# A change to a kernel

A Trainium2 kernel in raw Bass. Each change is traced through the code before it is run; then its result is given, and at the end why.

## The inputs

From the reference program:

~~~python
D_MODEL = 1024
BATCH = 1
SEQ = 512
DEPTH = 1
EPS = 1e-6
MLA_HEADS = 8
QK_NOPE = 64
QK_ROPE = 32
QK_HEAD = QK_NOPE + QK_ROPE
V_HEAD = 64
Q_LORA = 256
KV_LORA = 128
ROPE_THETA = 10000.0
Q_BLOCK = 128
RWKV_HEADS = 8
RWKV_HEAD = 64
RWKV_DIM = RWKV_HEADS * RWKV_HEAD
DECAY_LORA = 64
AAA_LORA = 64
GATE_LORA = 128
GN_EPS = 64e-5
PEER_HEADS = 8
N_KEYS = 128
N_EXPERTS = N_KEYS * N_KEYS
D_KEY = 256
HALF_KEY = D_KEY // 2
TOPK_HALF = 16
TOPK = 16
PEER_BLOCK = 64
N_BRANCH = 2
MLA_IN = Q_LORA + KV_LORA + QK_ROPE
RWKV_IN = 3 * RWKV_DIM + DECAY_LORA + AAA_LORA + GATE_LORA
GATE_IN = N_BRANCH * D_MODEL
IN_DIM = MLA_IN + RWKV_IN + GATE_IN
N_MOD = 6
N_MEM = 256
BLOCK = 128
FOX_HEADS = 8
FOX_HD = 64
SWA_HEADS = 8
SWA_KV_HEADS = 2
SWA_HD = 64
WINDOW = 128
MEM_HEADS = 4
MEM_HD = 128
N_BRANCH_2 = 3
N_EXPERTS_2 = N_KEYS * N_KEYS
PEER_QD = 256
PEER_TOPK = 16
PEER_CHUNK = 128
NEG_INF = -1e30
FOX_W = FOX_HEADS * FOX_HD
SWA_W = SWA_HEADS * SWA_HD
def setup_inputs(seed=0):
    out = dict(first_inputs(seed))
    for name, value in second_inputs(seed + 1).items():
        if name != "x":
            out[name + "_2"] = value
    return out
def setup_inputs(seed=0):
    import zlib
    import numpy as np
    out = dict(_drawn_inputs(seed))
    spreads = {}
    factors = {'norm_mix': 4.233,
     'q_a_norm': 8.0,
     'w_uq': 3.4,
     'kv_a_norm': 8.0,
     'q_norm': 8.0,
     'k_norm': 8.0,
     'w_decay_up': 25.36,
     'w_aaa_up': 3.107,
     'aaa_base': 5.052,
     'k_k': 63.072,
     'k_a': 6.852,
     'r_k': 3.221,
     'ln_x_w': 62.384,
     'ln_x_b': 64.0,
     'norm_ffn': 33.328,
     'norm1_g_2': 6.217,
     'b_gate_2': 64.0,
     'fox_q_g_2': 35.367,
     'fox_k_g_2': 34.523,
     'swa_q_g_2': 31.282,
     'swa_k_g_2': 30.807,
     'swa_sinks_2': 40.504,
     'mem_norm_g_2': 8.0,
     'mem_q_g_2': 21.927,
     'mem_k_g_2': 25.319,
     'norm2_g_2': 64.0,
     'decay_base': 3.85,
     'w_query': 2.755,
     'sub_keys1': 2.858,
     'sub_keys2': 2.8,
     'expert_down': 3.497,
     'expert_up': 2.895}
    for name, (base, spread) in spreads.items():
        noise = np.random.default_rng([zlib.crc32(name.encode()), seed]).standard_normal(out[name].shape)
        drawn = base * np.exp(spread * noise) if base else spread * noise
        out[name] = jnp.asarray(drawn.astype(out[name].dtype))
    for name, factor in factors.items():
        out[name] = (out[name] * factor).astype(out[name].dtype)
    return out
~~~

## The kernel

This version passes the check below. Parts that the changes do not touch are left out, as marked.

~~~python
import numpy as np
import concourse.bass as bass
from concourse import mybir
from contextlib import ExitStack
F32 = mybir.dt.float32
F32R = mybir.dt.float32r
U32 = mybir.dt.uint32
I32 = mybir.dt.int32
ALU = mybir.AluOpType
ACT = mybir.ActivationFunctionType
AX = mybir.AxisListType.X
ds = bass.ds
P = 128
S = 512
D = 1024
TT = S // P
DC = D // P
# ... lines 18 to 25 left out
Z_QA, Z_KV, Z_R, Z_K, Z_V, Z_WA, Z_GD, Z_GATE, Z_ROPE, Z_N = 0, 2, 3, 7, 11, 15, 16, 17, 33, 34
# ... lines 27 to 29 left out
NMEM = 256
Y_FQ, Y_FK, Y_FV, Y_SQ, Y_SKV, Y_MQ, Y_FF, Y_GATE, Y_N = 0, 4, 8, 12, 16, 18, 22, 23, 47
# ... lines 32 to 34 left out
class Chain:
# ... lines 36 to 48 left out
    def announce(self, ins, sem, count):
        ins.then_inc(sem, 1)
        self.eng.wait_ge(sem, count)
# ... lines 52 to 57 left out
    def ps(self, name, shape=(P, 512), dt=F32):
# ... lines 59 to 72 left out
def opening_stage(nc, k, columns, norm_gain, loads, xT, x_in, ccol, w_ada, bcol, mod, groups, sc, gain, rstd):
    with ExitStack() as stack:
        r = Room(nc, stack, "ada")
        sig, mean = r.sb("sig", [P, DC]), r.sb("mean", [P, S])
        sq = [r.sb(f"sq{u}", [P, S]) for u in range(2)]
        w = [r.sb(f"w{u}", [P, DC, 512]) for u in range(groups)]
        acc = [[r.sb(f"acc{u}{v}", [P, 512]) for v in range(2)] for u in range(2)]
        ps, ss = r.ps("ps"), r.ps("ss")
# ... lines 81 to 83 left out
        w_ready = [r.sem(f"w_ready{u}") for u in range(groups)]
        with nc.Block() as block:
            @block.sync
            def _(sp):
                sp.dma_start(columns[0], columns[1]).then_inc(columns_in, 16)
                for n in range(groups):
                    sp.dma_start(w[n][:], w_ada[n]).then_inc(w_ready[n], 16)
# ... lines 91 to 119 left out
            def _(dve):
# ... lines 121 to 124 left out
                for n in range(groups):
                    dve.wait_ge(w_ready[n], 16)
# ... lines 127 to 149 left out
BENT_AT = GROUP
WEIGH_AT = GROUP + 1
DIAG_AT = WEIGH_AT
UP_AT = DIAG_AT + 1
AHEAD = BUFS - UP_AT
BEATS = SLOTS + UP_AT + 6
# ... lines 156 to 161 stand in the diff
class Gather:
    def __init__(self, r, k, xT, layers, pairs):
        self.k, self.xT, self.layers = k, xT, layers
        self.hrow, self.sums = r.sb("hrow", [P, TT, D]), r.sb("sums", [P, D])
        self.pair = pairs + [r.sb(f"pair{u}", [P, 2 * D])[:] for u in range(len(pairs), BUFS)]
        self.diag = [r.sb(f"diag{u}", [P, BAND]) for u in range(DIAGS)]
# ... lines 168 to 170 left out
        self.chosen, self.dotted, self.bent_made, self.weighed, self.diag_made, self.added, self.kept, self.turned, self.moved = r.sem(
            "chosen", "dotted", "bent_made", "weighed", "diag_made", "added", "kept", "turned", "moved")
        self.landed = [r.sem(f"landed{u}") for u in range(BUFS)]
# ... lines 174 to 178 left out
    def pool(self, pool, n):
        for m in range(0 if n == 0 else n + AHEAD, n + AHEAD + 1):
            if m < SLOTS:
# ... lines 182 to 186 left out
                pool.indirect_dma_start(self.pair[m % BUFS], None, self.layers[t // TT][0],
                                        bass.IndirectOffsetOnAxis(ap=self.expert[:, t % TT, s:s + 1], axis=0)).then_inc(self.landed[m % BUFS], 16)
    def settle(self, pool):
        for u in range(BUFS):
            pool.wait_ge(self.landed[u], 16 * len(range(u, SLOTS, BUFS)))
        pool.dma_reset()
    def pe(self, pe, n):
        m = n - UP_AT
        if 0 <= m < SLOTS:
            t, s = divmod(m, NJ)
            pe.wait_ge(self.diag_made, m + 1)
            if s == 0 and t:
                pe.wait_ge(self.kept, 2 * t)
# ... lines 200 to 206 left out
        for u in range(2):
            t = self.tile_end(n, 2 + 2 * u)
            if t is not None:
                pe.wait_ge(self.kept, 2 * t + u + 1)
# ... lines 211 to 215 left out
    def act(self, act, n):
# ... lines 217 to 230 left out
        if t is not None:
# ... lines 232 to 234 left out
            for u in range(2):
                act.activation(self.sums[:, u * 512:(u + 1) * 512], self.acc[u][:], ACT.Copy).then_inc(self.kept, 1)
    def dve(self, dve, n):
# ... lines 238 to 243 left out
        if n < SLOTS:
            t, s = divmod(n, NJ)
            down = self.pair[n % BUFS][:, 0:D]
            dve.wait_ge(self.landed[n % BUFS], 16 * (n // BUFS) + 16)
# ... lines 248 to 268 left out
class Beats:
    def __init__(self, gather=None, first=0, last=0):
        self.gather, self.first, self.count = gather, first, last - first
    def over(self, points):
        self.points = points
        return self
    def at(self, i):
        return range(self.first + i * self.count // self.points, self.first + (i + 1) * self.count // self.points)
# ... lines 277 to 285 left out
    def pool(self, pool):
        for n in range(self.first, self.first + self.count):
# ... lines 288 to 294 left out
class AdaBeside:
    def __init__(self, r, k, w_ada, bcol, mod, first, sc):
        self.k, self.w_ada, self.bcol, self.mod, self.first, self.sc = k, w_ada, bcol, mod, first, sc
# ... lines 298 to 300 left out
        self.ps = r.ps("ps_ada")
        self.summed, self.used, self.product_ready = r.sem("ada_summed", "ada_used", "ada_product")
        self.w_ready = [r.sem(f"ada_in{h}") for h in range(2)]
    def load(self, sp, i, h):
        sp.wait_ge(self.used, 2 * i + h + 1)
        src = self.w_ada[self.first:, :, h * DC // 2:(h + 1) * DC // 2]
        sp.dma_start(self.w[h][:], src[ds(i, 1)].rearrange("a p c n -> (a p) c n")).then_inc(self.w_ready[h], 16)
    def sums(self, dve, i, q):
        w, acc = self.w[q // 2], self.acc
        if q % 2 == 0:
            dve.wait_ge(self.w_ready[q // 2], 16 * i + 16)
# ... lines 312 to 330 left out
def norm_stage(nc, name, k, src, chunks, width, gain, dst, shift=None, tokens=S, beats=None, fetch=None):
    beats = (beats or Beats()).over(2)
    with ExitStack() as stack:
# ... lines 334 to 337 left out
        with nc.Block(no_gpsimd_drain=True) as block:
# ... lines 339 to 354 left out
            def _(pe):
                for c in range(chunks):
                    pe.wait_ge(sq_ready, c + 1)
                    last = pe.matmul(ss[:, 0:tokens], k.ones[:], sq[:, c, :], start=c == 0, stop=c == chunks - 1)
# ... lines 359 to 362 left out
            def _(dve):
# ... lines 364 to 366 left out
                dve.tensor_scalar(mean[:], ss[:, 0:tokens], 1.0 / width, EPS, ALU.mult, ALU.add).then_inc(mean_ready, 1)
# ... lines 368 to 375 left out
def project_stage(nc, name, k, w_dram, act_in, kc, chunks, dst, tokens=S, add=None, ada=None, beats=None, normed=None):
    hosting = beats is not None
    beats = (beats or Beats()).over(chunks)
    with ExitStack() as stack:
        r = Room(nc, stack, name)
        hhi, hlo = (r.sb("hhi", [P, kc, tokens], F32R), r.sb("hlo", [P, kc, tokens], F32R))
        raw, whi, wlo = [[r.sb(f"{n}{u}", [P, kc, P], dt) for u in range(2)] for n, dt in (("raw", F32), ("whi", F32R), ("wlo", F32R))]
        ps = [r.ps(f"ps{u}") for u in range(4)]
        scaled, h_hi, h_lo, w_hi, split, made, used = r.sem("scaled", "h_hi", "h_lo", "w_hi", "split", "made", "used")
        w_ready = [r.sem(f"w_ready{u}") for u in range(2)]
# ... lines 386 to 395 left out
        with nc.Block() as block:
# ... lines 397 to 400 left out
            def _(sp):
                def body(n, q, i):
                    sp.wait_ge(split, n + 1)
                    src = w_dram[n] if isinstance(n, int) else w_dram[ds(n, 1)].rearrange("a p c e -> (a p) c e")
                    sp.dma_start(raw[q % 2][:], src).then_inc(w_ready[q % 2], 16)
# ... lines 406 to 409 left out
            def _(act):
                def body(n, q, i):
                    act.wait_ge(w_ready[q % 2], 8 * n + 16 - 8 * (q % 2))
                    act.wait_ge(made, n + 1)
                    act.activation(whi[q % 2][:], raw[q % 2][:], ACT.Copy).then_inc(w_hi, 1)
                for c in range(kc):
                    if normed:
                        act.wait_ge(scaled, c + 1)
                        act.activation(hhi[:, c, :], act_in[:, c, :], ACT.Identity, bias=normed[3][:, c:c + 1]).then_inc(h_hi, 1)
                    else:
                        act.activation(hhi[:, c, :], act_in[:, c, :], ACT.Copy).then_inc(h_hi, 1)
# ... lines 421 to 429 left out
            def _(pe):
                def body(n, q, i):
                    pe.wait_ge(split, n + 3)
                    pe.wait_ge(used, n + 1)
                    out = ps[q][:, 0:tokens]
                    for c in range(kc):
# ... lines 436 to 438 left out
                        last = pe.matmul(out, lo, hhi[:, c, :], start=False, stop=c == kc - 1)
                    last.then_inc(made, 1)
# ... lines 441 to 444 left out
                pe.sem_inc(made, 2)
                if beside:
                    pe.sem_inc(beside.product_ready, 1)
                pe.wait_ge(h_lo, kc)
                loop(pe, body)
            @block.vector
            def _(dve):
# ... lines 452 to 454 left out
                def body(n, q, i):
# ... lines 456 to 461 left out
                    dve.wait_ge(made, n + 3)
                    got = ps[q][:, 0:tokens]
# ... lines 464 to 473 left out
                def scale(c):
                    src, gain, rstd, _ = normed
                    dve.scalar_tensor_tensor(act_in[:, c, :], src[:, c, :], gain[:, c:c + 1], rstd[:], ALU.mult, ALU.mult).then_inc(scaled, 1)
# ... lines 477 to 479 left out
                for c in range(kc):
                    if normed and c + 2 < kc:
                        scale(c + 2)
                    dve.wait_ge(h_hi, c + 1)
                    if normed:
                        ins = dve.scalar_tensor_tensor(hlo[:, c, :], act_in[:, c, :], normed[3][:, c:c + 1], hhi[:, c, :].bitcast(F32), ALU.add, ALU.subtract)
                    else:
                        ins = dve.tensor_tensor(hlo[:, c, :], act_in[:, c, :], hhi[:, c, :].bitcast(F32), ALU.subtract)
                    ins.then_inc(h_lo, 1)
                split_w(0, 0)
# ... lines 490 to 497 stand in the diff
        ps = [r.ps(f"ps{u}") for u in range(4)]
        made, used = r.sem("made", "used")
        w_ready = [r.sem(f"w_ready{u}") for u in range(WEIGHT_TILES)]
        with nc.Block(no_gpsimd_drain=True) as block:
            @block.gpsimd
            def _(pool):
                beats.pool(pool)
            @block.sync
            def _(sp):
                for n in range(1, chunks):
# ... lines 508 to 513 stand in the diff
                    beats.act(act, n)
            @block.tensor
# ... lines 516 to 522 stand in the diff
                        pe.wait_ge(used, n - 3)
                    for c in range(kc):
                        last = pe.matmul(ps[n % 4][:, 0:tokens], w[n % WEIGHT_TILES][:, c, :], act_in[:, c, :], start=c == 0, stop=c == kc - 1)
                    last.then_inc(made, 1)
                    beats.pe(pe, n)
            @block.vector
            def _(dve):
                for n in range(chunks):
                    beats.dve(dve, n)
                    dve.wait_ge(made, n + 1)
                    got = ps[n % 4][:, 0:tokens]
# ... lines 534 to 539 left out
WEIGHT_TILES = 5
def latent_norms_stage(nc, k, jobs, loads, landed):
    with ExitStack() as stack:
        r = Room(nc, stack, "nl")
        whole = sum(src.shape[1] for src, _, _ in jobs)
        sq, mean, rstd = r.sb("sq", [P, whole, S]), r.sb("mean", [P, 2, S]), r.sb("rstd", [P, 2, S])
        ss = [r.ps(f"ss{u}") for u in range(2)]
        sq_ready, ss_ready, mean_ready, root_ready, chain = r.sem("sq_ready", "ss_ready", "mean_ready", "root_ready", "chain")
        with nc.Block() as block:
            @block.sync
            def _(sp):
                for dst, src in loads:
                    sp.dma_start(dst, src).then_inc(landed, 16)
# ... lines 553 to 583 left out
def mla_heads_stage(nc, k, z, g, cq, ckv, held, landed, count, qT, kT, v_tp, spare):
    with ExitStack() as stack:
# ... lines 586 to 594 left out
        ps = [r.ps(f"ps{u}") for u in range(4)]
        pt = [r.ps(f"pt{u}") for u in range(2)]
        made, taken, sums, roots, heads, turned, turned_used, reduced, sines, chain = r.sem(
            "made", "taken", "sums", "roots", "heads", "turned", "turned_used", "reduced", "sines", "chain")
# ... lines 599 to 603 left out
        with nc.Block() as block:
            @block.tensor
            def _(pe):
                pe.wait_ge(landed, 16 * count)
                for t in range(TT):
# ... lines 609 to 616 left out
                    pe.transpose(pt[0][:, 0:P], z[:, Z_ROPE, tok], k.ident[:]).then_inc(made, 1)
# ... lines 618 to 637 left out
            def _(dve):
                link = Chain(dve, chain)
                dve.wait_ge(landed, 16 * count)
# ... lines 641 to 653 left out
                for t in range(TT):
                    dve.wait_ge(made, t + 1)
# ... lines 656 to 703 left out
def attention_stage(nc, name, k, items, heads, vdim, oT, sunk_from=None, sinks=None, sunk_T=None, sunk_loads=(), loads=(), saves=(), beats=None, spare=(), fetch=None,
# ... lines 705 to 717 left out
    beats = (beats or Beats()).over(N + 4)
    with ExitStack() as stack:
# ... lines 720 to 724 left out
        ps = [r.ps(f"ps{u}") for u in range(SC)]
# ... lines 726 to 731 left out
        with nc.Block(no_gpsimd_drain=True) as block:
# ... lines 733 to 790 left out
            def _(act):
                if loads:
                    act.wait_ge(loaded, 16 * len(loads))
                for step in range(N + 4):
                    if step < N:
# ... lines 796 to 801 left out
                        if sunken(n):
# ... lines 803 to 805 left out
                            act.activation(esink[:, n:n + 1], sinks[:, h:h + 1], ACT.Exp,
                                           bias=nmax[:, n:n + 1]).then_inc(sunk, 1)
# ... lines 808 to 815 left out
            def _(dve):
# ... lines 817 to 820 left out
                def peak(n):
                    bias, w, h = items[n][2], width[n], items[n][4]
# ... lines 823 to 853 left out
    def __init__(self, heads, bias, values, lands, dst, sinks=None, rows=None, whole=False, apart=False):
        self.heads, self.bias, self.values, self.lands, self.dst, self.sinks = heads, bias, values, lands, dst, sinks
        self.rows, self.whole, self.apart = rows, whole, apart
        self.count, self.width = len(heads), heads[0][1].shape[-1]
        self.wide = self.count * self.width
def pair_attention_stage(nc, name, k, items, beats, spare, late_from, loads=(), late_loads=(), sink_loads=(), saves=(), fetch=None):
# ... lines 860 to 863 left out
    beats = beats.over(N + 4)
# ... lines 865 to 870 left out
        ps, pt = r.ps("ps", (P, 2, 512)), [r.ps(f"pt{u}") for u in range(2)]
# ... lines 872 to 875 left out
        cols = lambda n: slice(at[n], at[n + 1])
# ... lines 877 to 1009 left out
def rwkv_prepare_stage(nc, k, z, g, cols, hT, KKd, Rd, rk, sgate, dend, vT, kkT, bT, kdT, bonus):
    with ExitStack() as stack:
# ... lines 1012 to 1020 left out
        ps = [r.ps(f"ps{u}") for u in range(8)]
# ... lines 1022 to 1028 left out
        chunks = lambda ap: ap.rearrange("p m (c n) -> p (m c) n", n=CH)
        with nc.Block() as block:
# ... lines 1031 to 1080 left out
            def _(act):
# ... lines 1082 to 1084 left out
                for m in range(8):
                    act.wait_ge(products, m + 1)
                    dst, base = (ld, cols("decay_base")) if m < 4 else (a, cols("aaa_base"))
                    act.activation(dst[:, m % 4, :], ps[m][:], ACT.Sigmoid, bias=base[:, m % 4:m % 4 + 1]).then_inc(gated, 1)
# ... lines 1089 to 1157 left out
class SolveBuffers:
    def __init__(self, r, spare):
# ... lines 1160 to 1165 left out
        one = lambda n, shape: [r.sb(f"{n}{u}", shape)[:] for u in range(2)]
# ... lines 1167 to 1190 left out
def rwkv_solve_stage(nc, k, g, KKd, Rd, Bd, Kd, kkT, bT, kdT, vT, dend, y, spare, state):
    with ExitStack() as stack:
# ... lines 1193 to 1197 left out
        loaded, made, by_dve, by_act, decays_made, ready = r.sem("loaded", "made", "by_dve", "by_act", "decays_made", "ready")
# ... lines 1199 to 1206 left out
        with nc.Block() as block:
# ... lines 1208 to 1212 left out
            def _(pool):
                pool.wait_ge(loaded, 32)
                pool.tensor_tensor(decays[:], bcast(ident[:], RP * S // CH, 1), bcast(dend[:], CH, 2), ALU.mult).then_inc(decays_made, 1)
            @block.tensor
            def _(pe):
                seen = {True: 0, False: 0}
                def after(*jobs):
                    for job in jobs:
                        act_takes, count = taken[job]
                        if count > seen[act_takes]:
                            pe.wait_ge(by_act if act_takes else by_dve, count)
                            seen[act_takes] = count
                pe.wait_ge(ready, 1)
                for n, (step, u, part) in enumerate(order):
# ... lines 1227 to 1321 left out
                    last.then_inc(made, 1)
            @block.scalar
            def _(act):
                for n, (step, u, part) in enumerate(order):
                    if step not in BY_ACT:
                        continue
                    s, hs = u % 2, slice(4 * part, 4 * part + 4)
                    act.wait_ge(made, n + 1)
# ... lines 1330 to 1342 left out
            def _(dve):
# ... lines 1344 to 1350 left out
                for n, (step, u, part) in enumerate(order):
                    if step in BY_ACT:
                        continue
                    s, hs = u % 2, slice(4 * part, 4 * part + 4)
                    full = bank[n % 8][:, 0:RP * CH].rearrange("p (h n) -> p h n", n=CH)
                    dve.wait_ge(made, n + 1)
# ... lines 1357 to 1386 left out
def rwkv_finish_stage(nc, k, g, y, v_tp, bonus, sgate, oT, bufs):
    with ExitStack() as stack:
        r = Room(nc, stack, "rfin")
        lnw, lnb, wg = r.sb("lnw", [P, S]), r.sb("lnb", [P, S]), r.sb("wg", [P, S])
        mean, var, root = [r.sb(n, [P, TT * RH]) for n in ("mean", "var", "root")]
        sq = r.sb("sq", [P, TT * RH, RN])
        ps = [r.ps(f"ps{u}") for u in range(8)]
        loaded, gates, vars_, roots, rows, turned, chain = r.sem("loaded", "gates", "vars", "roots", "rows", "turned", "chain")
        with nc.Block() as block:
            @block.sync
            def _(sp):
                sp.dma_start(lnw[:], g["ln_x_w"].to_broadcast([P, S])).then_inc(loaded, 16)
                sp.dma_start(lnb[:], g["ln_x_b"].to_broadcast([P, S])).then_inc(loaded, 16)
                sp.dma_start(wg[:], g["w_gate_up"]).then_inc(loaded, 16)
            @block.tensor
            def _(pe):
                pe.wait_ge(loaded, 48)
                for t in range(TT):
                    pe.matmul(ps[t][:], sgate[:, t * P:(t + 1) * P], wg[:], start=True, stop=True).then_inc(gates, 1)
# ... lines 1406 to 1418 left out
            def _(dve):
# ... lines 1420 to 1435 left out
                s4 = sq[:].rearrange("p (t m o) n -> p t m o n", m=RP, o=2)
                b4 = bonus[:].rearrange("p t (m o) -> p t m o", o=2)
                for t in range(TT):
                    ins = dve.tensor_tensor(s4[:, t], v4[:, :, t], bcast(b4[:, t], RN, 3), ALU.mult)
                link(ins)
                link(dve.tensor_tensor(yg, yg, sq[:], ALU.add))
# ... lines 1442 to 1448 stand in the diff
        r = Room(nc, stack, name)
        w = [[r.sb(f"w{i}_{u}", [P, kc, P]) for u in range(2)] for i in range(nb)]
        part = r.sb("part", [P, nb, tokens])
# ... lines 1452 to 1457 stand in the diff
                beats.pool(pool)
            @block.sync
# ... lines 1460 to 1468 stand in the diff
            def _(act):
                for m in range(DC if squashes else 0):
                    for i in range(nb):
                        gate = z[:, gate0 + i * DC + m, :]
                        extra = {} if bias is None else {"bias": bias[:, i * DC + m:i * DC + m + 1]}
                        act.activation(gate, gate, ACT.Sigmoid, **extra).then_inc(squashed, 1)
                for dst, src, func in kept:
                    act.activation(dst, src, func)
                for n in range(nb * DC):
                    beats.act(act, n)
            @block.tensor
# ... lines 1480 to 1491 stand in the diff
            def _(dve):
                link = Chain(dve, chain)
                for m in range(DC):
                    for i in range(nb):
                        if squashes:
                            dve.wait_ge(squashed, nb * m + i + 1)
                        dve.wait_ge(made, nb * m + i + 1)
                        n = nb * m + i
                        dve.tensor_tensor(part[:, i, :], ps[n % 5][:, 0:tokens], z[:, gate0 + i * DC + m, :], ALU.mult).then_inc(taken, 1)
# ... lines 1501 to 1512 left out
class Choice:
# ... lines 1514 to 1525 left out
        self.ps = [r.ps(f"scores{u}") for u in range(2)]
# ... lines 1527 to 1556 left out
    def piece(self, dve, link, j, t, i):
# ... lines 1558 to 1568 left out
        elif i == LISTED:
            v4 = v[:].rearrange("p (h s) n -> p h s n", s=2)
            one, two = v4[:, :, 0, :], v4[:, :, 1, :]
            dve.tensor_tensor(cand[:, :, 0:MID], one[:, :, 0:1].to_broadcast([P, PH, K16]), two, ALU.add)
            dve.tensor_tensor(cand[:, :, LAST:PAIRS], one[:, :, 8:K16], two[:, :, 0:1].to_broadcast([P, PH, 8]), ALU.add)
            link(dve.tensor_tensor(cand[:, :, MID:LAST].rearrange("p h (a b) -> p h a b", b=8),
                                   bcast(one[:, :, 1:8], 8, 3), bcast(two[:, :, 0:8], 7, 2), ALU.add))
# ... lines 1576 to 1610 left out
def choose_stage(nc, name, k, g, gather, qT, keys_in, keys_of, tiles, beats, saves):
    beats = beats.over(PIECES * len(tiles))
# ... lines 1613 to 1647 left out
def query_stage(nc, name, k, g, gather, w_dram, hT, qT, tokens, keys_in, keys_of, tiles, rows, beats, later, first, load=None):
    chunks = 2 * PH
    W = 3
    rest = chunks + 1 + PIECES - LISTED
    beats, later = beats.over(rest), later.over(max(PIECES * (len(tiles) - 1), 1))
    t0, at0 = tiles[0]
    with ExitStack() as stack:
# ... lines 1655 to 1657 left out
        ps = [r.ps(f"ps{u}") for u in range(2)]
        pt = r.ps("pt")
        made, used, h_turned, h_kept = r.sem("made", "used", "h_turned", "h_kept")
        w_ready = [r.sem(f"w_ready{u}") for u in range(W)]
# ... lines 1662 to 1664 left out
        with nc.Block(no_gpsimd_drain=True) as block:
# ... lines 1666 to 1670 left out
            def _(sp):
                for n in range(1, chunks):
                    if n >= W:
                        sp.wait_ge(made, n - W + 1)
                    sp.dma_start(w[n % W][:], w_dram[n]).then_inc(w_ready[n % W], 16)
                    if n == W - 1:
                        choice.load(sp)
                if load:
                    sp.wait_ge(made, chunks)
# ... lines 1680 to 1683 left out
            def _(pe):
                for n in range(chunks):
                    if n == 0:
                        pe.wait_ge(first.landed, 16 * first.count)
                    else:
                        pe.wait_ge(w_ready[n % W], 16 * (n // W) + 16 * (n % W > 0))
# ... lines 1690 to 1693 left out
                    last.then_inc(made, 1)
# ... lines 1695 to 1730 left out
            def _(dve):
                link = Chain(dve, choice.chain)
                for n in range(chunks):
                    dve.wait_ge(made, n + 1)
                    dve.tensor_copy(qT[:, n, :], ps[n % 2][:, 0:tokens]).then_inc(used, 1)
# ... lines 1736 to 1748 left out
    beats = beats.over(1)
# ... lines 1750 to 1763 left out
def head_norm_stage(nc, name, row_pick, chunks, tokens=S, beats=None, forget=None, spare=None):
    N = len(chunks)
    beats = (beats or Beats()).over(2 * N)
    with ExitStack() as stack:
# ... lines 1768 to 1772 left out
        mean, ps = r.ps("mean"), [r.ps(f"ps{u}") for u in range(4)]
        loaded, ones_ready, squared, summed, mean_ready, rooted, inverted, spread, done, chain = r.sem(
            "loaded", "ones_ready", "squared", "summed", "mean_ready", "rooted", "inverted", "spread", "done", "chain")
        with nc.Block(no_gpsimd_drain=True) as block:
# ... lines 1777 to 1798 left out
            def _(pe):
                pe.wait_ge(ones_ready, 1)
                for n, (_, _, width, _, _) in enumerate(chunks):
                    pe.wait_ge(squared, n + 1)
                    pe.matmul(mean[0:2 * N, 0:tokens], ones[width][:, 2 * (N - n):2 * (2 * N - n)], sq[n % 2][:],
# ... lines 1804 to 1807 left out
                for n in range(N):
                    if n >= 4:
                        pe.wait_ge(done, n - 3)
                    pe.matmul(ps[n % 4][:, 0:tokens], pick[:, n, :], rstd[:], start=True, stop=True).then_inc(spread, 1)
                    beats.pe(pe, N + n)
            @block.vector
            def _(dve):
# ... lines 1815 to 1833 left out
                dve.tensor_scalar(rstd[:], mean[0:2 * N, 0:tokens], EPS, None, ALU.add).then_inc(mean_ready, 1)
                dve.wait_ge(rooted, 1)
                dve.reciprocal(rstd[:], rstd[:]).then_inc(inverted, 1)
                for n in range(N):
                    chunk, dst = chunks[n][0], chunks[n][4]
                    dve.wait_ge(spread, n + 1)
                    dve.scalar_tensor_tensor(dst, chunk, gains[:, n:n + 1], ps[n % 4][:, 0:tokens], ALU.mult, ALU.mult).then_inc(done, 1)
                    beats.dve(dve, N + n)
def turn_stage(nc, name, k, units, beats=None):
    beats = (beats or Beats()).over(len(units))
# ... lines 1844 to 1870 left out
class Forget:
    def __init__(self, r, z, bias, fq, fk, low, last_sum, cols):
        self.z, self.bias, self.fq, self.fk, self.low, self.last_sum, self.cols = z, bias, fq, fk, low, last_sum, cols
        self.tokens = cols.stop - cols.start
        self.v, self.least, self.mag, self.c, self.ones = [r.sb(n, [FH, self.tokens]) for n in ("v", "least", "mag", "c", "ones")]
        self.raised, self.absed, self.logged, self.summed, self.filled, self.moved, self.chain = r.sem(
            "raised", "absed", "logged", "summed", "filled", "moved", "forget_chain")
    def act(self, act):
# ... lines 1879 to 1883 left out
        act.activation(self.mag[:], self.mag[:], ACT.Ln, bias=1.0).then_inc(self.logged, 1)
    def dve_first(self, dve):
        self.link = link = Chain(dve, self.chain)
        dve.memset(self.ones[:], 1.0)
        link.announce(dve.tensor_scalar(self.v[:], self.z[0:FH, Y_FF, :], self.bias, None, ALU.add), self.raised, 1)
# ... lines 1889 to 1891 left out
    def dve_last(self, dve):
# ... lines 1893 to 1899 left out
        dve.tensor_copy(self.last_sum[:], c[:, self.tokens - 1:self.tokens]).then_inc(self.summed, 1)
# ... lines 1901 to 1904 left out
            sp.dma_start(self.fk[64 * (h % 2) + 1:64 * (h % 2) + 2, h // 2, :], self.low[h:h + 1, 0:self.cols.stop]).then_inc(self.moved, 16)
            sp.dma_start(self.fq[64 * (h % 2):64 * (h % 2) + 1, h // 2, :], self.c[h:h + 1, :]).then_inc(self.moved, 16)
        sp.wait_ge(self.moved, 2 * 16 * FH)
HALF = S // 2
HTILES = TT // 2
def tiles_of(chunk):
    return [chunk[:, t * P:(t + 1) * P] for t in range(chunk.shape[-1] // P)]
# ... lines 1912 to 1918 stand in the diff
class Past:
    def __init__(self, nc, r):
        self.fox_k = nc.dram_tensor("fox_k_scratch", [P, 4, HALF], F32, kind="Internal").ap()
        self.swa_k = nc.dram_tensor("swa_k_scratch", [P, HALF], F32, kind="Internal").ap()
        self.v = nc.dram_tensor("v_scratch", [P, 5, HTILES, P], F32, kind="Internal").ap()
        self.low, self.last_sum = r.sb("low", [FH, S]), r.sb("last_sum", [FH, 1])
def second_mixer(nc, k, ins, cols, past, xT, hT, room, memory, half, beats, first_tile):
    own = lambda stage: f"{stage}h{half}"
    now = slice(half * HALF, (half + 1) * HALF)
    other = slice((1 - half) * HALF, (2 - half) * HALF)
    first = half * HTILES
    here = lambda t: slice((t - first) * P, (t - first + 1) * P)
    x, h = xT[:, :, now], hT[:, :, now]
    norm_stage(nc, own("n3"), k, x, DC, D, cols("norm1_g_2"), h, tokens=HALF, beats=beats["n3"],
               fetch=lambda sp: first_tile.fetch(sp, ins["w_in_2"]))
    z, gates = room[:, 0:Y_GATE, :], room[:, 0:3 * DC, :]
    foxT, swaT, memT = hT[:, 0:4, other], hT[:, 4:8, other], room[:, 3 * DC:3 * DC + 4, :]
    project_beside_stage(nc, own("p2"), ins["w_in_2"], h, DC, Y_GATE, z, HALF, beats["p2"], first_tile)
    with ExitStack() as parts:
        a = Room(nc, parts, own("parts"))
# ... lines 1939 to 1944 left out
        fq, fk = a.sb("fq", [66, FH // 2, HALF]), a.sb("fk", [66, FH // 2, now.stop])
        with ExitStack() as rates:
            forget = Forget(Room(nc, rates, own("forget")), z, cols("b_forget")[0:FH], fq[:], fk[:], past.low, past.last_sum, now)
            head_norm_stage(nc, own("hn"), ins["row_pick"], heads, tokens=HALF, beats=beats["hn"], forget=forget,
                            spare=room[:, Y_GATE:, :].rearrange("p a n -> p (a n)"))
        tiles = range(first, first + HTILES)
        turn_stage(nc, own("vt"), k, [(tiles_of(z[:, Y_FV + i, :]), v[:, i, first:first + HTILES]) for i in range(4)]
                   + [(tiles_of(z[:, Y_SKV + 1, :]), v[:, 4, first:first + HTILES])], beats=beats["vt"])
        with ExitStack() as fox:
            a = Room(nc, fox, own("fox"))
            lanes = lambda o: slice(o * 64, o * 64 + 2)
            items = []
            both = lambda ap, count: bcast(ap, count, 1)
# ... lines 1958 to 1967 left out
            kept = [(fox_k[:, :, 0:HALF], past.fox_k), (swa_k[:, 0:HALF], past.swa_k), (v[:, :, 0:HTILES, :], past.v)]
# ... lines 1969 to 1977 left out
            mkv = z[:, Y_FK:Y_SQ, :]
            for c in range(GH // 2):
                for t in tiles:
                    pair = [(z[:, Y_MQ + head, here(t)], mkv[:, head, :], None) for head in (2 * c, 2 * c + 1)]
                    items.append(Item(pair, None, [[mkv[:, 4 + head, j * P:(j + 1) * P] for j in range(2)] for head in (2 * c, 2 * c + 1)],
                                      [(slice(0, P), o) for o in range(2)], memT[:, 2 * c:2 * c + 2, here(t)], whole=True))
            spare = [room[:, c:c + 2, :].rearrange("p a n -> p (a n)") for c in (Y_SKV, Y_FF, 3 * DC + 4, 3 * DC + 6)]
            pair_attention_stage(nc, own("foxa"), k, items, beats["attention"], spare, late_from, late_loads=[(mkv, memory)],
# ... lines 1986 to 1994 stand in the diff
               fetch=lambda sp: first_tile.fetch(sp, ins["w_peer_q"]))
MIXER_LENGTHS = {"n3": 2, "p2": 40, "hn": 15, "vt": 0, "attention": 52, "pg": 42, "mg": 21, "po": 12, "n4": 2,
                 "choose": 67}
FIRST_LENGTHS = {"choose1": 56, "mn": 7, "mp": 14, "mh": 14, "mt": 4, "mg": 15, "po": 13, "n2": 6, "query": 82, "choose": 55}
def experts_and_second_mixer(nc, r, k, ins, cols, xT, hT, mod, gain, room, pairs, first_tile):
    layers = [(ins["experts1"], ACT.Gelu_apprx_tanh, mod[:, 5 * DC:6 * DC]), (ins["experts2"], ACT.Gelu, None)]
    memory = nc.dram_tensor("memory_scratch", [P, 8, NMEM], F32, kind="Internal").ap()
# ... lines 2002 to 2006 left out
    beats = shared_out(gather, 0, half_done, FIRST_LENGTHS)
    early, late = slice(0, HALF), slice(HALF, S)
    gates, qT, mkv = room[:, 0:2 * DC, :], room[:, 2 * DC:2 * DC + 2 * PH, :], room[:, 2 * DC:3 * DC, :]
    mT = hT[:, :, early]
    query_stage(nc, "c0", k, ins, gather, ins["w_query"], hT[:, :, early], qT, HALF, ins["keys1"], keys_of_first, [(0, 0), (1, P)], [(0, 0), (1, P)],
                Beats(), beats["choose1"], first_tile, load=(mT, ins["memT"].rearrange("(c p) t -> p c t", p=P)))
    with ExitStack() as stack:
        m = Room(nc, stack, "mem")
        mv, stored = m.sb("mv", [P, 4, 2, P]), m.sem("memory_stored")
        memory_stages(nc, k, ins, cols, mT, mkv, mv, beats, first_tile)
        def store(sp):
            sp.dma_start(memory[:, 0:4, :], mkv[:, 0:4, :]).then_inc(stored, 16)
            sp.dma_start(memory[:, 4:8, :], mv[:].rearrange("p h j n -> p h (j n)")).then_inc(stored, 16)
# ... lines 2020 to 2026 stand in the diff
               fetch=lambda sp: first_tile.fetch(sp, ins["w_query"]))
    query_stage(nc, "c2", k, ins, gather, ins["w_query"], hT[:, :, late], room[:, 0:2 * PH, :], HALF, ins["keys1"], keys_of_first,
                [(2, 0), (3, P)], [(2, 0), (3, P)], beats["query"], beats["choose"], first_tile)
    past = Past(nc, r)
    starts = [half_done, first_layer_done]
    ends = [TT * NJ - AHEAD, (TT + HTILES) * NJ - AHEAD]
    for half in range(2):
        t = TT + HTILES * half
        beats = shared_out(gather, starts[half], ends[half], MIXER_LENGTHS)
        second_mixer(nc, k, ins, cols, past, xT, hT, room, memory, half, beats, first_tile)
        h, qT = hT[:, :, half * HALF:(half + 1) * HALF], room[:, 0:2 * PH, :]
        later = Beats(gather, ends[half], starts[1] if half == 0 else ends[1] + 48)
        query_stage(nc, f"c{t}", k, ins, gather, ins["w_peer_q"], h, qT, HALF, ins["keys2"], keys_of_second, [(t, 0), (t + 1, P)], [(t, 0), (t + 1, P)],
                    beats["choose"], later, first_tile)
# ... lines 2041 to 2045 left out
def build(nc, ins, where, out):
    with ExitStack() as whole:
# ... lines 2048 to 2052 left out
        xT, hT, mod = r.sb("xT", [P, DC, S]), r.sb("hT", [P, DC, S]), r.sb("mod", [P, 48])
        gain = r.sb("gain", [P, DC])
        cols = lambda n: k.columns[:, where[n][0]:where[n][1]]
        sc = r.sb("silu", [P, DC])
        z = r.sb("z", [P, Z_N, S])
        rstd = z[:, Z_ROPE, :]
        room = z[:, 0:Z_GD, :].rearrange("p a (u n) -> p (a u) n", n=HALF)
        first_half, late = slice(0, HALF), slice(HALF, S)
        loads = [(k.ident[:], ins["ident"]), (k.causal[:], ins["causal"]), (k.pair_ones[:], ins["pair_ones"]), (k.bands[:], ins["bands"])]
        with ExitStack() as mixer:
# ... lines 2063 to 2067 left out
            oT = m.sb("oT", [P, 4, S])
            with ExitStack() as mla:
                a = Room(nc, mla, "mla")
                qT, kT, v_tp = a.sb("qT", [QH, MH, S]), a.sb("kT", [QH, MH, S]), a.sb("v", [P, TT, MH, VH])
                with ExitStack() as heads:
                    b = Room(nc, heads, "latent")
                    landed = b.sem("landed")
# ... lines 2075 to 2080 left out
                    latent_norms_stage(nc, k, [(latents[0], 256, cols("q_a_norm")), (latents[1], 128, cols("kv_a_norm"))], loads, landed)
                    mla_heads_stage(nc, k, z, ins, *latents, held, landed, len(loads), qT, kT, v_tp, hT)
# ... lines 2083 to 2085 left out
            with ExitStack() as rwkv:
                a = Room(nc, rwkv, "rwkv")
                KKd, Rd, sgate = a.sb("KKd", [P, RP, S]), a.sb("Rd", [P, RP, S]), a.sb("sgate", [P, S])
                dend, bonus = a.sb("dend", [P, RP * S // CH]), a.sb("bonus", [P, TT, RH])
# ... lines 2090 to 2092 left out
                with ExitStack() as early:
                    rk = Room(nc, early, "early").sb("rk", [P, RP, S])
                    rwkv_prepare_stage(nc, k, z, ins, cols, hT, KKd, Rd, rk, sgate, dend, vT, kkT, bT, kdT, bonus)
                rT = a.sb("rT", [P, 4, S])
                rwkv_solve_stage(nc, k, ins, KKd, Rd, z[:, Z_R:Z_K, :], z[:, Z_K:Z_V, :], kkT, bT, kdT, vT, dend, y_of(rT),
                                 [z[:, n, :] for n in (Z_KV, Z_ROPE, Z_WA, Z_GD)], z[:, Z_QA:Z_KV, :].rearrange("p a (b m n) -> p (a b) m n", m=RP, n=CH))
                yT = a.sb("yT", [P, 4, S])
                rwkv_finish_stage(nc, k, ins, y_of(rT), vT[:], bonus, sgate, yT, None)
                kept = [(hT[:, 0:4, late], oT[:, :, late], ACT.Copy), (hT[:, 4:8, late], yT[:, :, late], ACT.Copy)]
                kept += [(room[:, c, :], z[:, Z_GATE + c, late], ACT.Sigmoid) for c in range(2 * DC)]
                merge_stage(nc, "mga", z[:, :, first_half], Z_GATE, [(ins["w_o_mla"], oT[:, :, first_half]), (ins["w_o_rwkv"], yT[:, :, first_half])],
                            hT[:, :, first_half], tokens=HALF, kept=kept)
            project_stage(nc, "poa", k, ins["w_out"], hT[:, :, first_half], DC, DC, xT[:, :, first_half], tokens=HALF, add=(mod[:, 2 * DC:3 * DC], xT[:, :, first_half]))
        gain_stage(nc, "g2", gain, cols("norm_ffn"), mod[:, 4 * DC:5 * DC])
        first_tile = FirstTile(r, z[:, Z_ROPE - 1:Z_N, :].rearrange("p a (c n) -> p (a c) n", n=P))
        pairs = [z[:, Z_GD + 4 * u:Z_GD + 4 * u + 4, :].rearrange("p a n -> p (a n)") for u in range(4)]
        norm_stage(nc, "n2a", k, xT[:, :, first_half], DC, D, gain, hT[:, :, first_half], tokens=HALF, shift=mod[:, 3 * DC:4 * DC], fetch=lambda sp: first_tile.fetch(sp, ins["w_query"]))
        experts_and_second_mixer(nc, r, k, ins, cols, xT, hT, mod, gain, room, pairs, first_tile)
# ... lines 2111 to 2134 left out
    first = lambda n: f[n][0]
# ... lines 2136 to 2204 left out
    ins = {n: nc.dram_tensor(f"in_{n}", list(v.shape), mybir.dt.from_np(v.dtype), kind="ExternalInput").ap()
           for n, v in arrays.items()}
# ... lines 2207 to 2210 left out
~~~

## The check

Each version is built for the chip and then run in the instruction-level simulator with its race detector on. The run must end, and the outputs must be finite and agree with the reference within bounds. A version can fail by a data race, a semaphore race, a deadlock, NaN or inf, wrong values, a read of memory that it has not written, or a refusal by the build. The simulator fills memory that was never written with NaN and refuses most reads of bytes that still belong to an earlier tile.

## Change 1, to the kernel above

~~~diff
--- before.py
+++ after.py
@@ -156,6 +156,10 @@
 class FirstTile:
     def __init__(self, r, tile):
         self.tile, self.landed, self.count = tile, r.sem("first_landed"), 0
+    def fetch_two(self, sp, one, two):
+        sp.dma_start(self.tile[:, 0:4, :], one[0]).then_inc(self.landed, 16)
+        sp.dma_start(self.tile[:, 4:8, :], two[0]).then_inc(self.landed, 16)
+        self.count += 2
     def fetch(self, sp, w_dram):
         sp.dma_start(self.tile[:], w_dram[0]).then_inc(self.landed, 16)
         self.count += 1
@@ -490,8 +494,8 @@
                 loop(dve, body)
                 if beside:
                     beside.finish(dve)
-def project_beside_stage(nc, name, w_dram, act_in, kc, chunks, dst, tokens, beats, first, add=None):
-    beats = beats.over(chunks)
+def project_beside_stage(nc, name, w_dram, act_in, kc, chunks, dst, tokens, beats, first, add=None, then=None):
+    beats, due = beats.over(chunks), 16 * first.count
     with ExitStack() as stack:
         r = Room(nc, stack, name)
         w = [first.tile] + [r.sb(f"w{u}", [P, kc, P]) for u in range(1, WEIGHT_TILES)]
@@ -508,6 +512,9 @@
                     if n >= WEIGHT_TILES:
                         sp.wait_ge(made, n - WEIGHT_TILES + 1)
                     sp.dma_start(w[n % WEIGHT_TILES][:], w_dram[n]).then_inc(w_ready[n % WEIGHT_TILES], 16)
+                if then:
+                    sp.wait_ge(made, (chunks - 1) // WEIGHT_TILES * WEIGHT_TILES + 1)
+                    then(sp)
             @block.scalar
             def _(act):
                 for n in range(chunks):
@@ -516,7 +523,7 @@
             def _(pe):
                 for n in range(chunks):
                     if n == 0:
-                        pe.wait_ge(first.landed, 16 * first.count)
+                        pe.wait_ge(first.landed, due)
                     else:
                         pe.wait_ge(w_ready[n % WEIGHT_TILES], 16 * (n // WEIGHT_TILES) + 16 * (n % WEIGHT_TILES > 0))
                     if n >= 4:
@@ -1442,7 +1449,7 @@
                 for t in range(TT):
                     dve.wait_ge(gates, t + 1)
                     dve.tensor_tensor(yt[:, t], yt[:, t], ps[t][:], ALU.mult).then_inc(rows, 1)
-def merge_stage(nc, name, z, gate0, branches, out, kc=4, bias=None, tokens=S, beats=None, fetch=None, squashes=True, kept=()):
+def merge_stage(nc, name, z, gate0, branches, out, kc=4, bias=None, tokens=S, beats=None, fetch=None, squashes=True, kept=(), first=None):
     nb = len(branches)
     beats = (beats or Beats()).over(nb * DC)
     with ExitStack() as stack:
@@ -1452,6 +1459,13 @@
         ps = [r.ps(f"ps{u}") for u in range(5)]
         made, taken, squashed, chain = r.sem("made", "taken", "squashed", "chain")
         w_ready = [[r.sem(f"w_ready{i}_{u}") for u in range(2)] for i in range(nb)]
+        early, due = (2, 16 * first.count) if first else (0, 0)
+        tile = lambda i, m: first.tile[:, kc * i:kc * i + kc, :] if m == 0 and i < early else w[i][m % 2][:]
+        def landed(pe, i, m):
+            if m == 0 and i < early:
+                pe.wait_ge(first.landed, due)
+            else:
+                pe.wait_ge(w_ready[i][m % 2], 16 * (m // 2 + (0 if i < early and m % 2 == 0 else 1)))
         with nc.Block(no_gpsimd_drain=True) as block:
             @block.gpsimd
             def _(pool):
@@ -1460,9 +1474,11 @@
             def _(sp):
                 for m in range(DC):
                     for i in range(nb):
+                        if m == 0 and i < early:
+                            continue
                         if m >= 2:
                             sp.wait_ge(made, nb * (m - 2) + i + 1)
-                        sp.dma_start(w[i][m % 2][:], branches[i][0][m]).then_inc(w_ready[i][m % 2], 16)
+                        sp.dma_start(tile(i, m), branches[i][0][m]).then_inc(w_ready[i][m % 2], 16)
                 if fetch:
                     fetch(sp)
             @block.scalar
@@ -1480,12 +1496,12 @@
             def _(pe):
                 for m in range(DC):
                     for i, (_, o) in enumerate(branches):
-                        pe.wait_ge(w_ready[i][m % 2], 16 * (m // 2 + 1))
+                        landed(pe, i, m)
                         n = nb * m + i
                         if n >= 5:
                             pe.wait_ge(taken, n - 4)
                         for c in range(kc):
-                            last = pe.matmul(ps[n % 5][:, 0:tokens], w[i][m % 2][:, c, :], o[:, c, :], start=c == 0, stop=c == kc - 1)
+                            last = pe.matmul(ps[n % 5][:, 0:tokens], tile(i, m)[:, c, :], o[:, c, :], start=c == 0, stop=c == kc - 1)
                         last.then_inc(made, 1)
                         beats.pe(pe, nb * m + i)
             @block.vector
@@ -1912,7 +1928,8 @@
 def memory_stages(nc, k, ins, cols, mT, mkv, mv, beats, first_tile):
     norm_stage(nc, "mn", k, mT, DC, D, cols("mem_norm_g_2"), mT, tokens=NMEM, beats=beats["mn"],
                fetch=lambda sp: first_tile.fetch(sp, ins["w_mem_kv"]))
-    project_beside_stage(nc, "mp", ins["w_mem_kv"], mT, DC, DC, mkv, NMEM, beats["mp"], first_tile)
+    project_beside_stage(nc, "mp", ins["w_mem_kv"], mT, DC, DC, mkv, NMEM, beats["mp"], first_tile,
+                         then=lambda sp: first_tile.fetch_two(sp, ins["w_o_mla"], ins["w_o_rwkv"]))
     head_norm_stage(nc, "mh", ins["row_pick"], [(mkv[:, i, :], cols("mem_k_g"), GD, 1.0, mkv[:, i, :]) for i in range(4)],
                     tokens=NMEM, beats=beats["mh"])
     turn_stage(nc, "mt", k, [(tiles_of(mkv[:, 4 + i, :]), mv[:, i]) for i in range(4)], beats=beats["mt"])
@@ -1986,9 +2003,10 @@
                                  fetch=lambda sp: first_tile.fetch(sp, ins["w_in_2"][Y_GATE:Y_N]),
                                  sink_loads=[(alibi[:], ins["alibi"]), (sinks[:], ins["swa_sinks"].to_broadcast([P, SH]))],
                                  loads=kept if half else [], saves=[] if half else [(there, here_) for here_, there in kept])
-    project_beside_stage(nc, own("pg"), ins["w_in_2"][Y_GATE:Y_N], h, DC, 3 * DC, gates, HALF, beats["pg"], first_tile)
+    project_beside_stage(nc, own("pg"), ins["w_in_2"][Y_GATE:Y_N], h, DC, 3 * DC, gates, HALF, beats["pg"], first_tile,
+                         then=lambda sp: first_tile.fetch_two(sp, ins["w_fox_o"], ins["w_swa_o"]))
     merge_stage(nc, own("mg2"), gates, 0, [(ins["w_fox_o"], foxT), (ins["w_swa_o"], swaT), (ins["w_mem_o"], memT)], h,
-                bias=cols("b_gate_2"), tokens=HALF, beats=beats["mg"],
+                bias=cols("b_gate_2"), tokens=HALF, beats=beats["mg"], first=first_tile,
                 fetch=lambda sp: first_tile.fetch(sp, ins["w_out_2"]))
     project_beside_stage(nc, own("po2"), ins["w_out_2"], h, DC, DC, x, HALF, beats["po"], first_tile, add=(k.ones, x))
     norm_stage(nc, own("n4"), k, x, DC, D, cols("norm2_g_2"), h, tokens=HALF, beats=beats["n4"],
@@ -2020,7 +2038,7 @@
             first_tile.fetch(sp, ins["w_out"])
             sp.wait_ge(stored, 32)
         merge_stage(nc, "mgb", gates, 0, [(ins["w_o_mla"], hT[:, 0:4, late]), (ins["w_o_rwkv"], hT[:, 4:8, late])], hT[:, :, early],
-                    tokens=HALF, beats=beats["mg"], fetch=store, squashes=False)
+                    tokens=HALF, beats=beats["mg"], fetch=store, squashes=False, first=first_tile)
     project_beside_stage(nc, "pob", ins["w_out"], hT[:, :, early], DC, DC, xT[:, :, late], HALF, beats["po"], first_tile,
                          add=(mod[:, 2 * DC:3 * DC], xT[:, :, late]))
     norm_stage(nc, "n2b", k, xT[:, :, late], DC, D, gain, hT[:, :, late], shift=mod[:, 3 * DC:4 * DC], tokens=HALF, beats=beats["n2"],
~~~

### Trace

1. Hunks in order.
- `FirstTile.fetch_two`: two DMAs into `tile[:, 0:4, :]` and `tile[:, 4:8, :]`, each adding 16 to `first_landed`; `count += 2`.
- `project_beside_stage`: new `then`, and `due = 16 * first.count` taken at entry. SP waits `made` at `(chunks - 1) // WEIGHT_TILES * WEIGHT_TILES + 1`, then calls `then(sp)`. PE waits `due` for chunk 0.
- `merge_stage`: new `first`, `early`, `due`, `tile()` and `landed()`. SP skips m = 0 for i < 2, and PE reads `tile(i, m)`.
- Callers: `mp` prefetches `w_o_mla`/`w_o_rwkv`, and `pg` prefetches `w_fox_o`/`w_swa_o`. `mg2` and `mgb` pass `first=first_tile`.

2. Shapes and bytes. The tile is `z[:, Z_ROPE - 1:Z_N, :]`, that is z rows 32 and 33, 2 x 512 floats, rearranged to [128, 8, 128]. Each half is [128, 4, 128]. The merge uses kc = 4, and its own load `sp.dma_start(tile(i, m), branches[i][0][m])` already puts the same DRAM slices into [P, 4, P] F32 buffers, so `one[0]` and `two[0]` match. For i = 0 the slice is 0:4 and for i = 1 it is 4:8, the same halves that `fetch_two` fills. The order of the arguments matches branch order: mla, rwkv for `mgb`; fox, swa for `mg2`. No new memory is allocated.

3. Can the prefetch overwrite a weight tile still being read by the projection? Slot 0 is `first.tile`, used by n = 0, 5, 10, ... For `mp`, chunks = 8: the last slot-0 chunk is n = 5, and the wait is 7 // 5 * 5 + 1 = 6. For `pg`, chunks = 24: the last is n = 20, and the wait is 23 // 5 * 5 + 1 = 21. `last.then_inc(made, 1)` sits on the last matmul of each chunk, so `made` = 6 or 21 means that chunk has been read. The Trainium skill's tensor engine page has matmuls completing in program order, so the earlier ones are done too. SP's own write of n = 20 into slot 0 was consumed by chunk 20 under `w_ready[0] >= 64`, so it landed before `made` reached 21. The overwrite is ordered.

4. Does the changed `count` break the projection's wait? The sync body is traced before the tensor body, and `then(sp)` raises `count` by 2 there. Reading `16 * first.count` inside the tensor body would then demand 32 increments that are issued only after chunk 5, which would hang. The code takes `due` at entry, before the blocks, so for `mp` it covers everything up to `w_mem_kv`, fetched in `mn`. That line closes the hang.

5. Could the wait on `first_landed` be met by the wrong increments? The Trainium skill's DMA page warns that two in-flight DMAs sharing a semaphore can satisfy an intermediate wait early. Let the count be C before `fetch_two`. The projection's wait is 16C, and PE passes it before chunk 0, hence before `made` = 6 and before the new DMAs issue. The merge's wait is 16(C + 2), the full sum of both, used for i = 0 and again for i = 1. No wait stands at 16(C + 1), so neither half can be taken early.

6. Is merge's `due` right when its own `fetch` bumps the count? `early, due = (2, 16 * first.count)` is evaluated before the blocks, so it holds C + 2, without the `w_out_2` or `w_out` fetch. Those increments are issued only after SP's last wait, at m = 7, i = nb - 1: nb * 5 + nb = 6nb. That is 18 for `mg2` and 12 for `mgb`, far past the PE waits at n = 0 and 1.

7. Does that fetch overwrite merge's weights in the tile? The readers are n = 0 and n = 1, so `made` = 2 frees the tile; SP has seen 6nb by then. In `mgb`, `store` is called at the same place, after the same loop; its first two DMAs touch DRAM and mkv/mv, not the tile. Its opening lines are printed, with a few left out before `first_tile.fetch`.

8. Run `landed` against SP. For i = 0, slot 0: m = 0 is skipped, and m = 2 is its first DMA. PE waits 16 * (1 + 0) = 16 at m = 2, 32 at m = 4, 48 at m = 6, and SP issues exactly three DMAs. Slot 1: m = 1 waits 16 * (0 + 1) = 16, and m = 7 waits 64 after four DMAs. For i = 2 in `mg2`, `i < early` is false, so m = 0 waits 16 and m = 6 waits 64, four DMAs. With `first` absent (`mga`), early = 0 and the old formula 16 * (m // 2 + 1) returns. The m = 4 DMA into slot 0 waits `made >= 2nb + i + 1`, so m = 2 is consumed first; increments in one slot do not overlap.

9. Deadlock in merge? SP starts with (m = 0, i = 2) where it exists, then the m = 1 loads, none waiting. At m = 2 it waits `made >= i + 1`, which PE supplies from the tile without needing any further SP load. The prefetch was issued in an earlier stage and waits on nothing.

10. Does anything between prefetch and use touch z rows 32 and 33? Between `mp` and `mgb` stand `mh` and `mt`, working on mkv and mv; mkv is in `room`, which is `z[:, 0:Z_GD]`, rows 0 to 15. Gather's `pairs` cover rows 16 to 31. Between `pg` and `mg2` there is no stage. The semaphore and tile belong to the outer Room, so they outlive each stage. No other `fetch` falls in either gap.

11. Later users: `po2` and `pob` compute `due` at entry, after the merge's fetch raised the count to C + 3, so they wait for w_out and all earlier loads. `query_stage` still reads `16 * first.count`, and no line printed in it fetches before its tensor body. New names (`tile`, `landed`, `early`, `due`) are local to their functions; the DVE lines left out in merge cannot be checked for them, but they had no such locals before.

12. Weighing: the riskiest new access is the overwrite of `first.tile` by `fetch_two` while the projection still uses slot 0, closed by `sp.wait_ge(made, (chunks - 1) // WEIGHT_TILES * WEIGHT_TILES + 1)`; next is the count change, closed by taking `due` at entry. No fault was found, so the version is expected to pass.

Verdict before the run: it passes the check (chance of passing: 94 in 100).

### Result

The version passed the check. It also gave the right result on a Trainium2 chip.

## Why change 1 passed

A near version deadlocked:

~~~text
DeadlockException: Deadlock detected!
simulate(): machine quiescent with 52 timeline(s) still parked — deadlock:
  core 0 I-7865: parked on SemWait { wait: SyncWait { sync_type: semaphore, id: 227, ant_name: Some("held_added"), wait_mode: sem_ge_imm, wait_value: Some(60), wait_reg: None }, receive_overhead_ns: 8 }
  core 0 I-7926: parked on SemWait { wait: SyncWait { sync_type: semaphore, id: 113, ant_name: Some("mp_made"), wait_mode: sem_ge_imm, wait_value: Some(1), wait_reg: None }, receive_overhead_ns: 0 }
[cut]
~~~

From that version to this one:

~~~diff
--- before.py
+++ after.py
@@ -496,5 +496,5 @@
                     beside.finish(dve)
 def project_beside_stage(nc, name, w_dram, act_in, kc, chunks, dst, tokens, beats, first, add=None, then=None):
-    beats = beats.over(chunks)
+    beats, due = beats.over(chunks), 16 * first.count
     with ExitStack() as stack:
         r = Room(nc, stack, name)
@@ -524,5 +524,5 @@
                 for n in range(chunks):
                     if n == 0:
-                        pe.wait_ge(first.landed, 16 * first.count)
+                        pe.wait_ge(first.landed, due)
                     else:
                         pe.wait_ge(w_ready[n % WEIGHT_TILES], 16 * (n // WEIGHT_TILES) + 16 * (n % WEIGHT_TILES > 0))
@@ -1460,9 +1460,9 @@
         made, taken, squashed, chain = r.sem("made", "taken", "squashed", "chain")
         w_ready = [[r.sem(f"w_ready{i}_{u}") for u in range(2)] for i in range(nb)]
-        early = 2 if first else 0
+        early, due = (2, 16 * first.count) if first else (0, 0)
         tile = lambda i, m: first.tile[:, kc * i:kc * i + kc, :] if m == 0 and i < early else w[i][m % 2][:]
         def landed(pe, i, m):
             if m == 0 and i < early:
-                pe.wait_ge(first.landed, 16 * first.count)
+                pe.wait_ge(first.landed, due)
             else:
                 pe.wait_ge(w_ready[i][m % 2], 16 * (m // 2 + (0 if i < early and m % 2 == 0 else 1)))
~~~

The easiest break is `first.count`, a Python counter read while instructions are emitted. `project_beside_stage` emits its sync body before its tensor body, and `then(sp)` runs `self.count += 2`.

In the near version the tensor body then emitted `pe.wait_ge(first.landed, 16 * first.count)` for chunk 0 with the two later loads counted in. Those loads are issued only after SP sees `made` reach 6 in `mp`, which needs chunk 5. PE therefore waits on loads that wait on PE.

The message agrees: I-7926 is parked on `mp_made` at 1, so no `mp` chunk finished. The parked PE wait is in the cut part. I-7926 is likely DVE's chunk 0 or SP's `n = 5`, since both wait for 1. The `held_added` wait at 60 is likely a consequence.

`due = 16 * first.count`, taken at entry, keeps the wait at loads issued before the stage. The merge has the same risk: its `fetch` raises `count` by 1 before the tensor body, and `early, due = (2, 16 * first.count)` closes it. A merge hang alone was not run.

The rule, that a threshold read from a Python counter is fixed when its line is emitted, comes from the code. The passing run and the chip result agree.

The trace in hindsight. The forecast was right, and step 4 decided it: it names the hang that the near version showed; step 6 closes the merge's copy.

Step 7, "with a few left out before `first_tile.fetch`", is false: the second `memory` DMA is line 2019 and `first_tile.fetch(sp, ins["w_out"])` opens the hunk at 2020, so none is left out.

Step 9, "which PE supplies from the tile", is false for i = 2 in `mg2`: `made >= 3` comes from n = 2, which reads `w[2][0]`, already loaded.

The other counts recompute: 6 and 21, 64, 18 and 12, 16/32/48. Step 11's "they had no such locals before" rested on left-out DVE lines; the pass settles that doubt for the simulator.

To carry over. When a change lets a stage issue a later prefetch on a semaphore whose expected value is a Python counter, check whether each wait in that stage reads the counter before or after the emitting code raises it.
